# A change to a kernel

A Trainium2 kernel in raw Bass. Each change is traced through the code before it is run; then its result is given, and at the end why.

## The inputs

From the reference program:

~~~python
D_MODEL = 1024
BATCH = 1
SEQ = 512
DEPTH = 2
GRID_W = 64
CTX_LEN = 256
N_MIXERS = 2
N_CONV_LAYERS = (DEPTH + 1) // 2
N_ATTN_LAYERS = DEPTH // 2
CONV_WIDTH = 31
HEAD_DIM = 64
N_HEADS = D_MODEL // HEAD_DIM
N_KV_HEADS = N_HEADS // 4
GQA_GROUP = N_HEADS // N_KV_HEADS
QKV_DIM = (N_HEADS + 2 * N_KV_HEADS) * HEAD_DIM
WINDOW = 128
BLOCK = 128
ROPE_BASE = 10000.0
D_FF = 2816
FFN_CONV_WIDTH = 3
EPS = 1e-6
NEG = -1e30
DEPTH_2 = 1
MIX_WIDTH = D_MODEL
ATTN_HEADS = 6
ATTN_KV_HEADS = 2
ATTN_GROUP = ATTN_HEADS // ATTN_KV_HEADS
ATTN_WIDTH = ATTN_HEADS * HEAD_DIM
ATTN_KV_WIDTH = ATTN_KV_HEADS * HEAD_DIM
BLOCK_Q = 128
N_BUCKETS = 32
MAX_EXACT = N_BUCKETS // 2
MAX_DISTANCE = WINDOW
RWKV_HEADS = 6
RWKV_HEAD_DIM = 64
RWKV_WIDTH = RWKV_HEADS * RWKV_HEAD_DIM
D_DECAY_LORA = 32
D_AAA_LORA = 32
D_MV_LORA = 16
D_GATE_LORA = 64
RWKV_SHIFT_COLS = 3 * RWKV_WIDTH + D_DECAY_LORA + D_AAA_LORA + D_GATE_LORA
MEM_TOKENS = 256
MEM_HEADS = 4
CONV_WIDTH_2 = 3
def setup_inputs(seed=0):
    out = dict(first_inputs(seed))
    for name, value in second_inputs(seed + 1).items():
        if name != "x":
            out[name + "_2"] = value
    return out
def setup_inputs(seed=0):
    import zlib
    import numpy as np
    out = dict(_drawn_inputs(seed))
    spreads = {}
    factors = {'norm1_g': 3.09,
     'conv_b_pw1': 8.0,
     'conv_b_dw': 4.605,
     'conv_ln_g': 2.749,
     'conv_ln_b': 7.936,
     'conv_b_pw2': 4.519,
     'attn_sink': 64.0,
     'ffn_b_dw': 4.151,
     'attn_q_norm_2': 5.678,
     'attn_k_norm_2': 5.225,
     'attn_sinks_2': 41.488,
     'rwkv_w2_2': 8.394,
     'rwkv_k_k_2': 26.946,
     'rwkv_ln_b_2': 33.91,
     'mem_norm_g_2': 6.989,
     'mem_q_norm_2': 8.0,
     'mem_k_norm_2': 8.0,
     'conv_b_2': 11.91,
     'rel_bias_2': 4.381,
     'rwkv_a2_2': 3.026,
     'rwkv_k_a_2': 4.545,
     'rwkv_ln_w_2': 6.387,
     'ffn_norm_g_2': 2.743}
    for name, (base, spread) in spreads.items():
        noise = np.random.default_rng([zlib.crc32(name.encode()), seed]).standard_normal(out[name].shape)
        drawn = base * np.exp(spread * noise) if base else spread * noise
        out[name] = jnp.asarray(drawn.astype(out[name].dtype))
    for name, factor in factors.items():
        out[name] = (out[name] * factor).astype(out[name].dtype)
    return out
~~~

## The kernel

This version passes the check below. Parts that the changes do not touch are left out, as marked.

~~~python
from contextlib import ExitStack
import concourse.bass as bass
from concourse import mybir
import numpy as np
P = 128
D = 1024
KD = D // P
SEQ = 512
CTX = 256
TOK = SEQ + CTX
DFF = 2816
FT = DFF // P
HALF = FT // 2
HD = 64
# ... lines 15 to 32 left out
def done(n):
    return n + LEAD
# ... lines 35 to 69 left out
NORMS = ["n10", "ln", "n20", "n11", "n21"]
NN = {s: i for i, s in enumerate(NORMS)}
# ... lines 72 to 93 left out
    before = np.where(k >= q, 0.0, NEG).astype(np.float32)
    after = np.where(k <= q, 0.0, NEG).astype(np.float32)
# ... lines 96 to 120 left out
class Program:
    def __init__(self, nc, ctx, A):
        self.nc, self.A, self.ctx = nc, A, ctx
        base = -(-nc.sbuf_base // 64) * 64
        self.top = base
        def region(nbytes):
            at = self.top
            self.top += -(-nbytes // 64) * 64
            return at
        def at(name, offset, shape, dt=F32):
            return nc.alloc_sbuf_tensor_at(name, [P] + shape, dt, offset=offset)
# ... lines 132 to 135 left out
        self.x_hi = at("x_hi", r_x, [KD, TOK], F32R)
        self.x_lo = at("x_lo", r_x + KD * TOK * 4, [KD, TOK], F32R)
# ... lines 138 to 152 left out
        self.prm = at("prm", region(PT * P * 4), [PT * P])
        self.kb = at("kb", region(3 * P * 4), [3 * P])
        self.mods = at("mods", region(96 * 2 * 4), [96, 2])
        self.scg = at("scg", region(64 * 4), [2, 2, 2, KD])
        self.b2g1 = at("b2g1", region(16 * 4), [2, KD])
        self.sinks = at("sinks", region(24 * 4), [24])
        self.one = at("one", region(32), [8])
        self.pick = at("pick", region(32), [8])
        self.sm_max = at("sm_max", region(64), [4])
# ... lines 162 to 167 stand in the diff
        self.sk2 = at("sk2", region(64), [6, 2], F32R)
        self.omu = at("omu", region(64), [10])
        self.kn = at("kn", region(192), [2, 24])
        self.mod_rows_at = region(4 * 256 * 4)
        self.mod_rows = at("mod_rows", self.mod_rows_at, [4 * 256])
        r_s = region(8 * TOK * 4)
# ... lines 174 to 177 left out
        self.n_t = at("n_t", r_s + 2 * ln, [2, TOK])
        self.n_y = at("n_y", r_s + 4 * ln, [2, TOK])
# ... lines 180 to 209 left out
        def nxt(name, shape, dt=F32):
            nonlocal o
            t = at(name, o, shape, dt)
            o += int(np.prod(shape)) * 4
            return t
        self.kf = nxt("kf", [3 * P + 2 * SEQ + 2 * P])
        self.q2 = nxt("q2", [8, 2, SEQ], F32R)
        r_k = o
# ... lines 218 to 224 stand in the diff
        self.vt = at("vt", r_x + KD * TOK * 4, [KD, TOK])[:, 0:6, SEQ:TOK]
        self.qs = at("qs", r_s, [4, SEQ])
        o = self.mod_rows_at
        self.p1 = nxt("p1", [3, 648])
        self.pt1 = nxt("pt1", [2, 5 * 4 * P])
        assert o <= r_s + 8 * ln
        o = r_s
        self.p2 = nxt("p2", [3, 264])
        self.pt2 = nxt("pt2", [2, 2 * 6 * P])
        assert o <= r_s + 16 * 1024
        o = r_s + 16 * 1024
        self.bias_lo = nxt("bias_lo", [6, 2 * P], F32R)
        k2_lo = [nxt("k2_lo0", [SEQ], F32R), at("k2_lo1", self.mod_rows_at, [SEQ], F32R)]
# ... lines 238 to 250 left out
        self.bias = nxt("bias", [6, 2 * P], F32R)
# ... lines 252 to 287 left out
        self.at = at
        self.ps = ctx.enter_context(nc.psum_tensor("ps", [P, 4096], F32))
    def sem(self, name, counting=True):
        return self.ctx.enter_context(self.nc.semaphore(name))
    def pair(self, n, lo=0, hi=TOK):
        return self.ps[:, n * 1024 + lo:n * 1024 + hi]
# ... lines 294 to 308 left out
def build(nc, A, out, stop=None):
    with ExitStack() as ctx:
        build_in(nc, ctx, A, out, stop)
def build_in(nc, ctx, A, out, stop):
    M = Program(nc, ctx, A)
# ... lines 314 to 345 left out
    x_ready = sem("x_ready")
    h_ready = sem("h_ready")
# ... lines 348 to 353 left out
    half_t = sem("half_t")
    half_y = sem("half_y")
    half_x = sem("half_x")
# ... lines 357 to 379 left out
    att_m = sem("att_m")
# ... lines 381 to 388 left out
    fr_ready = sem("fr_ready")
# ... lines 390 to 392 left out
    k_lo = sem("k_lo")
# ... lines 394 to 426 left out
    def load_stream(sp, name):
# ... lines 428 to 443 left out
        for i in range(4 * full, n):
            if name == "qkv" and i == 2:
                sp.wait_ge(tile_done, done(Q0["qkv"]))
                sp.dma_start(M.kf[:, :], A["k_first"]).then_inc(s_kf, 16)
# ... lines 448 to 450 left out
    def low_stream(pool, name, first=0, last=None):
        K, q0 = ROWS_OF[name], Q0[name]
        n, full = N_CHUNKS[name], N_CHUNKS[name] // 4
        def one(it, u):
            slot = (q0 + u) % 2
            pool.wait_ge(hi_ready, done(q0 + 4 * it + u + 1))
            pool.tensor_tensor(M.w_lo[:, slot, 0:K * P], M.raw[:, slot, 0:K * P],
                               M.w_hi[:, slot, 0:K * P].bitcast(F32), ALU.subtract).then_inc(lo_ready, 1)
# ... lines 459 to 470 left out
    def high(act, name, it, u):
# ... lines 472 to 482 left out
        act.activation(M.w_hi[:, slot, 0:K * P], M.raw[:, slot, 0:K * P], ACT.Copy).then_inc(hi_ready, 1)
# ... lines 484 to 494 left out
    def tile_products(pe, name, u, t0, tn, k, at=None):
        K, q0 = ROWS_OF[name], Q0[name]
        slot, pair = (q0 + u) % 2, PW1_PAIR[u] if name == "pw1" else (q0 + u) % 4
# ... lines 498 to 500 left out
        at = t0 if at is None else at
# ... lines 502 to 514 left out
        for n, (t0, tn) in enumerate(segs):
# ... lines 516 to 521 left out
    def first_two(pe, name, segs, norm, between=None):
        for step in range(KD + LAG):
            for u, k in ((0, step), (1, step - LAG)):
                if not 0 <= k < KD:
                    continue
# ... lines 527 to 530 left out
                elif u == 0:
                    pe.wait_ge(x_ready, done(8 * NN[norm] + k + 1))
                for t0, tn in segs:
                    mm = tile_products(pe, name, u, t0, tn, k)
                if k == KD - 1:
# ... lines 536 to 549 stand in the diff
                        continue
                    if k == 0 and part == 0:
                        chunk_start(pe, name, 0, u)
                    if u == 0 and part == 0:
                        pe.wait_ge(half_x, done(8 * ni + k + 1))
                    elif u == 0:
                        pe.wait_ge(x_ready, done(8 * i + k + 1))
# ... lines 557 to 559 left out
    def last_two_halves(pe, name):
        norm = EARLY[name]
        at = {"pw2": (2, 7), "down01": (0, 5), "wo": (0, 5)}[name]
        for m, part in ((6, 0), (7, 0), (6, 1), (7, 1)):
            t0, t1 = PARTS[norm][part]
# ... lines 565 to 598 left out
        if norm in SPLIT:
# ... lines 600 to 612 left out
    def start_sp(sp):
        sp.dma_start(M.kb[:, :], A["k_base"]).then_inc(s_kb, 16)
# ... lines 615 to 632 left out
        sp.dma_start(M.sinks[:, 0:16], A["attn_sink"][0:1, :].to_broadcast([P, 16])).then_inc(s_cst, 16)
        sp.dma_start(M.sinks[:, 16:22], A["attn_sinks_2"][0:1, :].to_broadcast([P, 6])).then_inc(s_cst, 16)
    ada_src = A["ada_w"].rearrange("l (kt p) c -> p l kt c", p=P)
    def rows_load(act):
        act.dma_start(M.x_rows[:, 0:4, :], A["x"][0].rearrange("(t p) d -> p t d", p=P)).then_inc(s_rows, 16)
        act.dma_start(M.x_rows[:, 4:6, :], A["ctx"][0].rearrange("(t p) d -> p t d", p=P)).then_inc(s_rows, 16)
# ... lines 639 to 651 left out
    def pw1_sp(sp):
# ... lines 653 to 661 left out
        def pair(n):
            for t in (2 * n, 2 * n + 1):
                if t < REST:
                    ada_load(sp, t)
# ... lines 666 to 671 left out
        sp.wait_ge(x_ready, done(8))
# ... lines 673 to 705 left out
    def start_act(act):
        for k in range(KD):
            act.wait_ge(start_t, done(k + 1))
            act.activation(M.h[:, k, :], M.pair(k % 3), ACT.Copy).then_inc(start_c, 1)
# ... lines 710 to 727 left out
        at = mods_at(g) + n % 4 // 2 * P
# ... lines 729 to 756 left out
    def group_act(act, g, layer, column):
# ... lines 758 to 761 left out
        act.activation(rows_, M.ps[:, mods_at(g):mods_at(g) + 256], ACT.Copy).then_inc(mod_rows, 1)
# ... lines 763 to 765 left out
        at = layer * 6 * D + column
# ... lines 767 to 837 left out
    def scale_of(name, k, s):
        if name in ("n10", "n20", "n11", "n21"):
            l, w = int(name[2]), int(name[1]) - 1
            return M.scg[:, l, w, s, k:k + 1], M.mods[:, 48 * l + 24 * w + k, s:s + 1]
        if name == "ln":
            return M.col("conv_ln_g", k), M.col("conv_ln_b", k)
    NORM_W = {"n10": TOK, "ln": TOK, "n20": TOK, "n11": TOK, "n21": SEQ}
    NORM_Q = {"n10": 0, "ln": Q0["pw2"], "n20": Q0["up00"], "n11": Q0["qkv"], "n21": Q0["up10"]}
# ... lines 846 to 859 left out
    def norm_pair(name):
        return 1 if name == "n10" else (NORM_Q[name] + 2) % 4
    def norm_pe(pe, name):
        i, pair, w = NN[name], norm_pair(name), NORM_W[name]
        pe.wait_ge(evac, done(NORM_Q[name]))
        pe.wait_ge(sq_used, done(7 * i + 7))
        for t0, tn in (BOTH if w == TOK else LAT):
# ... lines 867 to 869 left out
    SPLIT = ["n20", "n11", "n21"]
    PARTS = {"n20": ((0, SEQ), (SEQ, TOK)), "n11": ((0, SEQ), (SEQ, TOK)), "n21": ((0, CTX), (CTX, SEQ))}
# ... lines 872 to 877 left out
        t0, t1 = PARTS[norm][part]
# ... lines 879 to 882 left out
        part = PIECES[n][1]
        return (0, NORM_W[name]) if part is None else PARTS[name][part]
    def wait_h(eng, name, k, part):
        if part == 0 and k >= 6:
            eng.wait_ge(half_h, done(2 * SPLIT.index(name) + k - 5))
        else:
            eng.wait_ge(h_ready, done(H[NORM_H[name]] - 8 + k + 1))
    def square_act(act, name, n):
        before = sums_before(name)
        t0, t1 = piece_cols(name, n)
        k = PIECES[n][0] if name in SPLIT else n
        if name in SPLIT:
            wait_h(act, name, k, PIECES[n][1])
            src = M.h[:, k, t0:t1]
        else:
            src = norm_source(act, name, k)
        if n == 0:
            act.wait_ge(x_ready, done(8 * NN[name]))
            if name == "n11":
                act.wait_ge(g_ready, done(HALF * 2))
            if name == "n21":
                act.wait_ge(att_x, done(16))
        if n >= 3:
            act.wait_ge(sq_used, done(before + n - 2))
        dst = M.n_sq[:, n % 2, t0:t1] if n else M.n_t[:, 0, t0:t1]
        act.activation(dst, src, ACT.Square).then_inc(sq_ready, 1)
    def add_square_dve(dve, name, n):
        if n == 0:
            return
        t0, t1 = piece_cols(name, n)
# ... lines 913 to 915 left out
        dve.tensor_tensor(M.n_t[:, 0, t0:t1], M.n_sq[:, n % 2, t0:t1], M.n_t[:, 0, t0:t1], ALU.add).then_inc(sq_used, 1)
    def half_sums(pe, norm, part):
        t0, t1 = PARTS[norm][part]
        nb, q = (t1 - t0) // P, NORM_Q[norm]
# ... lines 920 to 927 left out
        t0, t1 = PARTS[norm][part]
        return M.gate[0:(t1 - t0) // P, which, SEQ + part * P:SEQ + (part + 1) * P]
    def half_root_act(act, norm, part):
        t0, t1 = PARTS[norm][part]
        nb, q = (t1 - t0) // P, NORM_Q[norm]
        act.wait_ge(half_stat, done(2 * SPLIT.index(norm) + part + 1))
        act.activation(half_row(norm, part, 1), M.pair((q + part) % 4, SEQ, SEQ + P)[0:nb, :], ACT.Sqrt, scale=1.0 / D,
                       bias=M.one[0:nb, 0:1]).then_inc(half_sd, 1)
    def half_root_dve(dve, norm, part):
        dve.wait_ge(half_sd, done(2 * SPLIT.index(norm) + part + 1))
        dve.reciprocal(half_row(norm, part, 0), half_row(norm, part, 1)).then_inc(half_rt, 1)
    def half_roots(pe, norm, part):
        t0, t1 = PARTS[norm][part]
        nb = (t1 - t0) // P
        at = part_cols(norm, part)[0]
        pe.wait_ge(half_rt, done(2 * SPLIT.index(norm) + part + 1))
        if part == 0:
            pe.wait_ge(half_h, done(2 * SPLIT.index(norm) + 1))
        else:
            pe.wait_ge(evac, done(NORM_Q[norm] - 1))
        for b in range(nb):
# ... lines 949 to 977 stand in the diff
        square_act(act, norm, 5)
        own(7)
        square_act(act, norm, 6)
        square_act(act, norm, 7)
        own(8)
# ... lines 983 to 1000 stand in the diff
        add_square_dve(dve, norm, 5)
        own(7)
        add_square_dve(dve, norm, 6)
        add_square_dve(dve, norm, 7)
        own(8)
        half_root_dve(dve, norm, 0)
# ... lines 1007 to 1017 stand in the diff
        for k in range(KD):
            half_times_dve(dve, norm, 1, k)
            half_low_dve(dve, norm, 1 if k else 0, (k - 1) % KD)
        half_low_dve(dve, norm, 1, KD - 1)
    def root_table(act):
        act.activation(M.one[:, 7:8], eps_col, ACT.Sqrt)
    def early_act(act, stream, m):
        if stream in EARLY and m:
            square_act(act, EARLY[stream], m - 1)
        if stream == "down11":
            if m < KD:
                act.wait_ge(mem_t, done(m + 1))
                act.activation(M.h[:, m, SEQ:TOK], M.pair(m % 4, SEQ, SEQ + CTX), ACT.Copy).then_inc(mem_ready, 1)
# ... lines 1031 to 1043 left out
    class Deferred:
        def __init__(self, name, cols, gain, squares, hi, lo):
            self.cols, self.gain, self.squares = cols, gain, squares
            self.hi, self.lo = hi, lo
            self.high, self.x, self.sq, self.sum = (sem(f"{name}_{x}") for x in ("high", "x", "sq", "sum"))
# ... lines 1049 to 1056 left out
    def parts_act(act, X, k):
        t0, t1 = X.cols
# ... lines 1059 to 1067 left out
        act.activation(X.hi[:, k, :], M.h[:, k, t0:t1], ACT.Identity, scale=X.gain(k), bias=0.0).then_inc(X.high, 1)
# ... lines 1069 to 1074 left out
    def parts_dve(dve, X, k):
        t0, t1 = X.cols
        dve.wait_ge(X.high, done(k + 1))
        dve.scalar_tensor_tensor(out=X.lo[:, k, :], in0=M.h[:, k, t0:t1], scalar=X.gain(k),
                                 in1=X.hi[:, k, :].bitcast(F32), op0=ALU.mult, op1=ALU.subtract).then_inc(X.x, 1)
# ... lines 1080 to 1093 left out
    def memo_stats_pe(pe):
        pe.wait_ge(MEMO.sum, done(7))
        pe.wait_ge(evac, done(Q0["mem_kv"] - 1))
        pe.matmul(memo_ps(), ones, M.n_t[:, 0, SEQ:TOK], start=True, stop=True).then_inc(mix_stat, 1)
    def mix_stats_pe(pe):
# ... lines 1099 to 1102 left out
        pe.matmul(odd(3), ones, M.n_t[:, 1, 0:SEQ], start=True, stop=True).then_inc(mix_stat, 1)
    def memo_stats_act(act):
        act.wait_ge(mix_stat, done(1))
        act.activation(M.rm[:, :], memo_ps(), ACT.Sqrt, scale=1.0 / D, bias=eps_col).then_inc(mix_sd, 1)
    def mix_stats_act(act):
        act.wait_ge(mix_t, done(1))
        act.activation(M.rt0[:, :], M.rt0[:, :], ACT.Sqrt, scale=1.0 / D, bias=eps2_col).then_inc(mix_sd, 1)
        act.activation(M.r1[:, :], odd(2), ACT.Sqrt, scale=1.0 / D, bias=eps_col).then_inc(mix_sd, 1)
# ... lines 1111 to 1114 left out
    def mix_stats_dve(dve):
# ... lines 1116 to 1118 left out
        dve.tensor_tensor(M.rt0[:, :], odd(3), M.rt0[:, :], ALU.add).then_inc(mix_t, 1)
# ... lines 1120 to 1122 left out
    def ffn2_stats_pe(pe):
        pe.wait_ge(FFN2.sum, done(7))
        pe.matmul(odd_bank("up20", 2), ones, M.n_t[:, 0, 0:SEQ], start=True, stop=True).then_inc(ffn2_stat, 1)
    def ffn2_stats_act(act):
        act.wait_ge(ffn2_stat, done(1))
        act.activation(M.rt[:, :], odd_bank("up20", 2), ACT.Sqrt, scale=1.0 / D, bias=eps_col).then_inc(ffn2_sd, 1)
# ... lines 1129 to 1132 left out
    def norm_act(act, name):
        i, pair, w = NN[name], norm_pair(name), NORM_W[name]
# ... lines 1135 to 1144 left out
        for k in range(KD):
            act.wait_ge(t_ready, done(8 * i + k + 1))
            if k >= 2:
                act.wait_ge(x_ready, done(8 * i + k - 1))
# ... lines 1149 to 1152 left out
            for s, t0, t1 in norm_segs(name):
                scale, shift = scale_of(name, k, s)
                ins = act.activation(dst[:, t0:t1], M.n_t[:, k % 2, t0:t1], fn, scale=scale, bias=shift)
            act.drain()
            act.activation(M.x_hi[:, k, 0:w], M.n_y[:, k % 2, 0:w], ACT.Copy).then_inc(y_ready, 1)
    def norm_dve(dve, name):
        i, pair, w = NN[name], norm_pair(name), NORM_W[name]
# ... lines 1160 to 1162 left out
        dve.reciprocal(M.pair(pair, 0, w), M.n_y[:, 0, 0:w]).then_inc(rstd_ready, 1)
# ... lines 1164 to 1166 left out
        def low(k):
            dve.wait_ge(y_ready, done(8 * i + k + 1))
            dve.tensor_tensor(M.x_lo[:, k, 0:w], M.n_y[:, k % 2, 0:w], M.x_hi[:, k, 0:w].bitcast(F32),
                              ALU.subtract).then_inc(x_ready, 1)
        for k in range(KD):
            src = norm_source(dve, name, k)
            dve.tensor_tensor(M.n_t[:, k % 2, 0:w], M.pair(pair, 0, w), src, ALU.mult).then_inc(t_ready, 1)
# ... lines 1174 to 1195 left out
    def finish_pe(pe):
        pe.wait_ge(h_ready, done(H[h_count[order[-1]]]))
        pe.wait_ge(evac, done(q_end))
        pe.wait_ge(x_ready, done(8 * sum(st in NN for st in order)))
# ... lines 1200 to 1203 left out
    def finish_dve(dve):
        for t in range(SEQ // P):
            dve.wait_ge(out_t, done(t + 1))
            dve.tensor_copy(M.rows_out_t[:, t, :], M.pair(t, 0, D)).then_inc(out_c, 1)
# ... lines 1208 to 1212 left out
    M.rows_out_t = rows_out
# ... lines 1214 to 1218 left out
    DVE_TAPS = TAPS - PE_TAPS - POOL_TAPS
    NEXT_AT = 12
    def pw1_dve(dve):
# ... lines 1222 to 1233 left out
        for j in range(8):
            dve.wait_ge(v_ready, done(j + 1))
            dve.wait_ge(pe_taps, done(j + 1))
            for i in range(DVE_TAPS):
# ... lines 1238 to 1240 left out
                for n, (t0, t1, at) in enumerate(((0, SEQ, VLAT), (SEQ, TOK, VCTX))):
# ... lines 1242 to 1244 left out
                    step = (2 * DVE_TAPS + 1) * j + 2 * i + n
                    if i:
                        dve.wait_ge(tap_done, done(step - 1))
# ... lines 1248 to 1251 left out
            dve.tensor_tensor(M.pair(j % 2), M.pc[:, j % 2, :], M.pair(j % 2), ALU.add).then_inc(tap_done, 1)
    SUMS = POOL_TAPS - 1
    def tap_act(act, j, n):
# ... lines 1255 to 1264 left out
        for t0, t1, at in ((0, SEQ, VLAT), (SEQ, TOK, VCTX)):
            ins = act.activation(dst[:, t0:t1], M.vp[:, j % 3, at - PAD + tap:at - PAD + tap + t1 - t0], ACT.Identity,
                                 scale=M.prm[:, c:c + 1], bias=0.0)
# ... lines 1268 to 1275 left out
    def pw1_act(act):
        groups = 0
        def sigmoid(j):
# ... lines 1279 to 1281 left out
            act.activation(M.gate[:, j % 2, :], M.pair(2), ACT.Sigmoid,
                           bias=M.col("conv_b_pw1", j + 8)).then_inc(gate_ready, 1)
# ... lines 1284 to 1314 left out
    def copy_conv(act, j):
        pair = j % 2
        act.wait_ge(tap_done, done((2 * DVE_TAPS + 1) * (j + 1)))
        act.activation(M.cv[:, j, :], M.pair(pair), ACT.Identity, bias=M.col("conv_b_dw", j)).then_inc(cv_ready, 1)
# ... lines 1319 to 1321 left out
        pair = Q0["pw2"] % 4
        pe.wait_ge(evac, done(Q0["pw2"] - 4))
        pe.wait_ge(cv_sum, done(6))
        for t0, t1, half in ((0, 384, 0), (384, SEQ, 1), (SEQ, TOK, 1)):
# ... lines 1326 to 1328 left out
        for t0, tn in BOTH:
# ... lines 1330 to 1339 left out
    def cv_sum_pool(pool, j):
# ... lines 1341 to 1345 left out
        if j == 1:
            pool.tensor_tensor(M.cv_sum, halves(0), halves(1), ALU.add).then_inc(cv_sum, 1)
            return
        pool.wait_ge(cv_sum, done(j - 1))
        pool.tensor_tensor(M.cv_sum, M.cv_sum, halves(j), ALU.add).then_inc(cv_sum, 1)
# ... lines 1351 to 1369 left out
    def mean_dve(dve):
        pair = Q0["pw2"] % 4
        dve.wait_ge(mu_ready, done(1))
        for k in range(KD):
            dve.scalar_tensor_tensor(out=M.cv[:, k, :], in0=M.pair(pair), scalar=-1.0 / D, in1=M.cv[:, k, :],
                                     op0=ALU.mult, op1=ALU.add).then_inc(cv_cent, 1)
    def pw2_act(act):
        q0 = Q0["pw2"]
        def gains(m, parts):
            for s, (t0, tn) in parts:
                o = M.pair((q0 + m) % 4, t0, t0 + tn)
                ins = act.activation(o, o, ACT.Identity, scale=M.mods[:, 16 + m, s:s + 1],
                                     bias=M.b2g1[:, s, m:m + 1])
# ... lines 1383 to 1397 left out
    def pw2_dve(dve):
# ... lines 1399 to 1407 left out
        for m in range(6):
            dve.wait_ge(f_res, done(m + 1))
            dve.tensor_tensor(M.h[:, m, :], M.pair((q0 + m) % 4), M.h[:, m, :], ALU.add).then_inc(evac, 1)
# ... lines 1411 to 1421 left out
    def up_act(act, b, hf, w):
# ... lines 1423 to 1425 left out
        for i in range(2 * HALF):
# ... lines 1427 to 1437 left out
            for t, pr, dst in ((0, pa, M.f_a), (1, pb, M.f_b)):
                ins = act.activation(dst[:, slot, 0:w], M.pair(pr, 0, w), ACT.Identity,
                                     scale=ffn_cols(b, zero_tap, t, hf, j), bias=ffn_cols(b, None, t, hf, j))
# ... lines 1441 to 1446 left out
            act.activation(g_hi[:, bass.ds(j, 1), 0:w], M.pair(pb, 0, w), ACT.Copy).then_inc(ghi_ready, 1)
    def up_dve(dve, b, hf, w):
# ... lines 1449 to 1452 left out
        for it, u in chunks(dve, 2 * HALF):
# ... lines 1454 to 1481 left out
            dve.tensor_tensor(g_lo[:, bass.ds(j, 1), 0:w], M.pair(pb, 0, w),
                              g_hi[:, bass.ds(j, 1), 0:w].bitcast(F32), ALU.subtract).then_inc(g_ready, 1)
# ... lines 1484 to 1494 left out
    def piece_dve(dve, name, n, gain):
        m, part = PIECES[n]
        norm, q0 = EARLY[name], Q0[name]
        t0, t1 = PARTS[norm][part]
# ... lines 1499 to 1501 left out
        else:
            dve.wait_ge(half_tile, done(2 * SPLIT.index(norm) + m - 5))
# ... lines 1504 to 1508 left out
    def down_dve(dve, b, hf, w):
# ... lines 1510 to 1514 left out
        for m in range(8):
# ... lines 1516 to 1519 left out
            for s, (t0, tn) in enumerate(BOTH if w == TOK else LAT):
                o = M.h[:, m, t0:t0 + tn]
                src = M.pair((q0 + m) % 4, t0, t0 + tn)
                if b == 2:
                    dve.tensor_tensor(o, src, o, ALU.add)
                else:
                    dve.scalar_tensor_tensor(out=o, in0=src, scalar=M.mods[:, 48 * b + 40 + m, s:s + 1],
                                             in1=o, op0=ALU.mult, op1=ALU.add)
            dve.drain().then_inc(evac, 1)
            dve.drain().then_inc(h_ready, 1)
# ... lines 1530 to 1537 stand in the diff
            self.heads, self.products, self.acc, self.hi, self.lo = heads, products, acc, hi, lo
    SCALE = HD ** -0.5
    TURN_BANK, OUT_BANK = 4, 7
    TURN, VALUES, OUT_A, OUT_D, HIGH, LOW = 1, 2, 2, 3, 6, 7
    class Attention:
        def __init__(self, groups, p, pt, before):
            self.groups, self.p, self.pt = groups, p, pt
            self.units = [x for g in groups for x in g.heads]
            self.group_of = [n for n, g in enumerate(groups) for _ in g.heads]
            self.u0, self.g0, self.t0, self.ea0, self.ed0 = before
            self.turned, self.brought_a, self.brought_d, self.piece = [], [], [], []
            pieces, a, d = [], 0, 0
            for x in self.units:
                self.piece.append(len(pieces))
                for _, _, eng in x.parts:
                    a, d = a + (eng == "A"), d + (eng == "D")
                    pieces.append((eng, a if eng == "A" else d))
                self.turned.append(len(pieces))
                self.brought_a.append(a)
                self.brought_d.append(d)
            self.pieces = pieces
            self.last = [max(u for u, n in enumerate(self.group_of) if n == g) for g in range(len(groups))]
# ... lines 1560 to 1566 left out
    def att_pe(pe, X):
        n_u = len(X.units)
        def scores(u):
# ... lines 1570 to 1612 left out
    def bring_out(eng, copy, X, u, which, turned, brought):
        x, g = X.units[u], X.group_of[u]
        for m, (k0, nk, by) in enumerate(x.parts):
            if by != which:
                continue
# ... lines 1618 to 1622 left out
            copy(x.place(X.pt[:, g % 2, :])[:, k0 // P:(k0 + nk) // P, :],
                 M.ps[:, at:at + nk].rearrange("p (t k) -> p t k", k=P)).then_inc(brought, 1)
    def att_dve(dve, X):
        n_u = len(X.units)
        def negated(u):
            x, b = X.units[u], u % 4
# ... lines 1629 to 1638 stand in the diff
            dve.tensor_scalar(p, p, M.sm_rd[:, b:b + 1], None, ALU.mult).then_inc(att_n, 1)
        def low(g):
            grp = X.groups[g]
            dve.wait_ge(att_h, done(X.g0 + g + 1))
            dve.tensor_tensor(grp.lo, grp.acc, grp.hi.bitcast(F32), ALU.subtract).then_inc(att_x, 1)
        for u in range(n_u + LOW):
# ... lines 1645 to 1648 left out
            if 0 <= u - OUT_D < n_u:
                bring_out(dve, dve.tensor_copy, X, u - OUT_D, "D", att_t, att_ed)
            for g in X.groups_at(u, LOW):
                low(g)
    def att_act(act, X):
        n_u = len(X.units)
        def exps(u):
            x, b = X.units[u], u % 4
# ... lines 1657 to 1662 stand in the diff
        def copy(dst, src):
            return act.activation(dst, src, ACT.Copy)
        def high_part(g):
            grp = X.groups[g]
            act.wait_ge(att_o, done(X.g0 + g + 1))
            act.activation(grp.hi, grp.acc, ACT.Copy).then_inc(att_h, 1)
        for u in range(n_u + LOW):
            if u < n_u:
                exps(u)
            if 0 <= u - OUT_A < n_u:
                bring_out(act, copy, X, u - OUT_A, "A", att_t, att_ea)
            for g in X.groups_at(u, HIGH):
                high_part(g)
    kf_rot, kf_low, kf_high = (M.kf[:, i * P:(i + 1) * P] for i in range(3))
    kf_cos, kf_sin = M.kf[:, 3 * P:3 * P + SEQ], M.kf[:, 3 * P + SEQ:3 * P + 2 * SEQ]
    kf_mask = 3 * P + 2 * SEQ
    def qkv_segs(it, u):
        return LAT if not isinstance(it, int) or 4 * it + u < 8 else BOTH
    def qkv_act(act):
        q0 = Q0["qkv"]
        def split(n):
            act.wait_ge(q_sum, done(n + 1))
            act.activation(M.q2[0:HD, n, 0, :], rope_ps(n)[0:HD, :], ACT.Copy)
            act.activation(M.q2[HD:P, n, 1, :], rope_ps(n)[HD:P, :], ACT.Copy).then_inc(q_hi, 1)
        for n in range(12):
# ... lines 1688 to 1690 left out
            if n < 8:
                if n >= 4:
                    act.wait_ge(q_sum, done(n - 3))
                act.activation(M.qs[:, n % 4, :], M.pair(pr, 0, SEQ), ACT.Copy).then_inc(evac, 1)
            else:
                dst = (M.k_ if n < 10 else M.v_)[:, n % 2, :]
                act.activation(dst, M.pair(pr), ACT.Copy).then_inc(evac, 1)
# ... lines 1698 to 1706 stand in the diff
        return [M.qs[:, i % 4, :] for i in range(8)] + [M.k_[:, i, 0:SEQ] for i in range(2)]
    def rope_ps(n):
        return M.pair((Q0["qkv"] + n) % 4, SEQ, 2 * SEQ)
    def qkv_pe(pe):
        q0 = Q0["qkv"]
# ... lines 1712 to 1723 left out
        for n in range(12):
# ... lines 1725 to 1728 left out
            if n == 2:
                pe.wait_ge(x_ready, done(8 * (NN["n11"] + 1)))
            if 1 <= n <= 10:
                rotate(n - 1)
    def qkv_dve(dve):
        dve.wait_ge(s_kf, 16)
        def low(n):
            dve.wait_ge(q_hi, done(n + 1))
            dve.tensor_tensor(M.q2[HD:P, n, 0, :], rope_ps(n)[0:HD, :], M.q2[0:HD, n, 0, :].bitcast(F32), ALU.subtract)
            dve.tensor_tensor(M.q2[0:HD, n, 1, :], rope_ps(n)[HD:P, :], M.q2[HD:P, n, 1, :].bitcast(F32),
                              ALU.subtract).then_inc(q_lo, 1)
        for n, x in enumerate(rope_tiles()):
            dve.wait_ge(evac, done(Q0["qkv"] + n + 1))
            dve.tensor_tensor(M.gate[:, n % 2, 0:SEQ], x, kf_cos, ALU.mult)
            dve.wait_ge(rope_r, done(n + 1))
            dve.tensor_tensor(rope_ps(n), rope_ps(n), kf_sin, ALU.mult)
            dve.drain()
            if n < 8:
                dve.tensor_tensor(rope_ps(n), rope_ps(n), M.gate[:, n % 2, 0:SEQ], ALU.add).then_inc(q_sum, 1)
# ... lines 1748 to 1758 stand in the diff
    def prep_pe(pe):
        pe.wait_ge(evac, done(Q0["wo"]))
        pe.wait_ge(q_lo, done(8))
        def both_halves(g):
            if g == 0:
                pe.wait_ge(rope_c, done(2))
            if g >= 2:
                pe.wait_ge(k_lo, done(g - 1))
# ... lines 1767 to 1779 left out
    def prep_act(act):
        for g in range(4):
            act.wait_ge(turn_t, done(g + 1 + g // 2))
            act.activation(M.k_hi[:, g, :], M.pair(DUP_PAIR[g]), ACT.Copy).then_inc(turn_c, 1)
            if g == 1:
                act.wait_ge(turn_t, done(3))
                act.activation(M.vt, M.ps[:, 2048:2048 + 1536].rearrange("p (t c) -> p t c", c=256), ACT.Copy)\
                    .then_inc(turn_c, 1)
    def prep_dve(dve):
        for g in range(4):
            dve.wait_ge(turn_c, done(g + 1 + g // 2))
# ... lines 1791 to 1797 stand in the diff
            for i in range(4):
                lo, hi = max(i - 1, 0), min(i + 1, 3)
                nb = (hi - lo + 1) * P
                nk = CTX + nb
                heads = []
                for r in range(4):
                    q = M.q2[:, 2 * g + r // 2, r % 2, i * P:(i + 1) * P]
                    h = 4 * g + r
                    at = SEQ - nb
                    scores = [(at, nb, q, M.k_hi[:, g, lo * P:(hi + 1) * P], True),
                              (at, nb, q, M.k_lo[:, g, lo * P:(hi + 1) * P], False)]
                    if lo < i:
# ... lines 1810 to 1820 stand in the diff
                        for a in (0, 1):
                            yield (M.ps[a * HD:(a + 1) * HD, OUT_BANK * 512:OUT_BANK * 512 + 2 * P]
                                   .rearrange("p (c k) -> p c k", c=2),
                                   M.vt[:, t, g * HD:(g + 1) * HD], pt4[:, n, a::2, :], n == 0, n == len(tiles) - 1)
                t_ = slice(i * P, (i + 1) * P)
                out_.append(Group(heads, products,
                                  M.ps[:, OUT_BANK * 512:OUT_BANK * 512 + 2 * P].rearrange("p (c k) -> p c k", c=2),
                                  M.x_hi[:, 2 * g:2 * g + 2, t_], M.x_lo[:, 2 * g:2 * g + 2, t_]))
        return out_
    ATT1 = Attention(groups1(), M.p1, M.pt1, (0, 0, 0, 0, 0))
    def attn_pe(pe):
        pe.wait_ge(fr_ready, done(2))
        pe.wait_ge(turn_c, done(5))
        pe.wait_ge(k_lo, done(4))
# ... lines 1835 to 1840 stand in the diff
        def piece(n):
            m = PIECES[n][0]
            piece_dve(dve, "wo", n, M.mods[:, 48 + 16 + m, 0:1])
        for m in range(6):
            dve.wait_ge(tile_done, done(q0 + m + 1))
            o = M.h[:, m, 0:SEQ]
            dve.scalar_tensor_tensor(out=o, in0=M.pair((q0 + m) % 4, 0, SEQ), scalar=M.mods[:, 48 + 16 + m, 0:1],
                                     in1=o, op0=ALU.mult, op1=ALU.add).then_inc(evac, 1)
# ... lines 1849 to 1851 left out
    class Steps:
        def __init__(self, name, names):
            self.sem, self.names, self.next = sem(name), names, 0
        def after(self, eng, name):
            eng.wait_ge(self.sem, done(self.names.index(name) + 1))
# ... lines 1857 to 1912 left out
    def tables_act(act):
        act.wait_ge(tile_done, done(Q0["mem_kv"]))
        act.wait_ge(g_ready, done(4 * HALF))
        act.dma_start(M.ks[:, :], A["k_second"]).then_inc(s_k2, 16)
        act.dma_start(M.lw[0:32, :], A["rwkv_w2_2"][0]).then_inc(s_k2, 16)
        act.dma_start(M.lw[32:64, :], A["rwkv_a2_2"][0]).then_inc(s_k2, 16)
        act.dma_start(M.lw[64:128, :], A["rwkv_g2_2"][0]).then_inc(s_k2, 16)
        act.dma_start(M.w0b[:, :], A["rwkv_w0_2"][0:1, :].to_broadcast([P, 384])).then_inc(s_k2, 16)
        act.dma_start(M.hot[:, :], A["k_hot"]).then_inc(s_k2, 16)
        act.activation(M.relb[:, :], M.kb[:, P:P + 8], ACT.Copy)
        act.drain()
        act.dma_start(M.relb[0:32, 0:6], A["rel_bias_2"]).then_inc(s_k2, 16)
    def mem_load_act(act):
        act.wait_ge(x_ready, done(8 * (NN["n21"] + 1)))
        act.dma_start(M.m_rows[:, :, :], A["mem_2"][0].rearrange("(t p) d -> p t d", p=P)).then_inc(s_mem, 16)
# ... lines 1928 to 2043 left out
    def w_in_act(act):
# ... lines 2045 to 2048 left out
        for p in range(17):
            high(act, "w_in", p // 4, p % 4)
            if p == 0:
                act.activation(M.fr2[:, :], M.kb[:, 0:2 * P], ACT.Copy)
                S_S.mark(act.activation(M.sk2[:, :, :], M.sinks[:, 16:22].unsqueeze(2).to_broadcast([P, 6, 2]), ACT.Copy,
                                        scale=1.0 / (HD * SCALE)), "fr")
            if p >= SHIFTED_AT:
                V_S.after(act, f"y{p}")
                c = W_IN_ORDER[p]
                S_S.mark(act.activation(M.pj[:, c, :], M.pair((Q0["w_in"] + p) % 4, 0, SEQ), ACT.Identity,
                                        scale=M.omu[:, c - 5:c - 4], bias=0.0), f"os{p}")
# ... lines 2060 to 2090 left out
            if p == 15:
                T_S.after(act, "bias")
                for n in range(3):
                    ins = act.activation(M.bias[:, 2 * n:2 * n + 2, :], halves(odd(BIAS_BANK[n])), ACT.Copy,
                                         scale=1.0 / SCALE)
# ... lines 2096 to 2154 left out
    def groups2():
        out_ = []
        for i in range(4):
            lo = max(i - 1, 0)
            nb = (i - lo + 1) * P
            heads = []
            for hh in range(6):
                c, g = hh // 2, hh // 3
                def place(pt, hh=hh):
                    return pt.rearrange("p (t r k) -> p t r k", r=6, k=P)[:, :, hh, :]
                q = (q_a, q_b)[hh % 2](c, slice(0, P))[:, i // 2, i % 2 * P:(i % 2 + 1) * P]
                scores = [(0, nb, q, M.k2_hi[:, g, lo * P:(i + 1) * P], True),
# ... lines 2167 to 2186 left out
        for hh in range(4):
            rows_ = slice(HD * (hh % 2), HD * (hh % 2) + HD)
            heads = []
            for i in range(4):
                def place(pt, i=i):
# ... lines 2192 to 2370 left out
        at = (6 + hh % 2) * 512 + (hh // 2) * HD
# ... lines 2372 to 2374 left out
    def heads(ap, h=3):
# ... lines 2376 to 2400 left out
    def rw_pe(pe):
# ... lines 2402 to 2488 left out
        def state(n):
            S_S.after(pe, f"ub{n}")
            def place(hh):
# ... lines 2492 to 2552 left out
    def rw_act(act):
# ... lines 2554 to 2566 left out
        def turned(n):
            T_S.after(act, f"yt{n}")
            for c in C3:
                ins = act.activation(M.y1[:, c, :], bank(6, P, c * P), ACT.Identity,
                                     scale=M.col("rwkv_ln_w_2", c), bias=M.col("rwkv_ln_b_2", c))
# ... lines 2572 to 2602 left out
        for step in (deviation, turned, high_part):
# ... lines 2604 to 2690 left out
        for step in (state_and_variance, normed, gated, low_part):
# ... lines 2692 to 2708 left out
    M.n_param_dma = count_param_dmas()
# ... lines 2710 to 2901 left out
~~~

## The check

Each version is built for the chip and then run in the instruction-level simulator with its race detector on. The run must end, and the outputs must be finite and agree with the reference within bounds. A version can fail by a data race, a semaphore race, a deadlock, NaN or inf, wrong values, a read of memory that it has not written, or a refusal by the build. The simulator fills memory that was never written with NaN and refuses most reads of bytes that still belong to an earlier tile.

## Change 1, to the kernel above

~~~diff
--- before.py
+++ after.py
@@ -162,6 +162,7 @@
         self.sm_neg = at("sm_neg", region(64), [4])
         self.sm_sum = at("sm_sum", region(64), [4])
         self.sm_rd = at("sm_rd", region(64), [4])
+        self.sm_e = at("sm_e", region(64), [4])
         self.cend = at("cend", region(48 * 4), [4, 3, 4])
         self.gn = at("gn", region(6 * 6 * 4), [6, 6])
         self.fmg = at("fmg", region(32), [KD])
@@ -218,7 +219,7 @@
         self.k_hi = nxt("k_hi", [4, TOK], F32R)
         self.k_lo = nxt("k_lo", [4, TOK], F32R)
         self.fr = nxt("fr", [4 * P], F32R)
-        self.sk = nxt("sk", [16, 2], F32R)
+        self.nsk = nxt("nsk", [16])
         assert o <= r_g + 2 * HALF * TOK * 4, o - r_g
         self.v_ = at("v_", r_k + 2 * TOK * 4, [2, TOK])
         self.k_ = at("k_", r_k + 6 * TOK * 4, [2, TOK])
@@ -536,14 +537,14 @@
                     mm.then_inc(tile_done, 1)
                     if u == 0 and between:
                         between()
-    HALF_LAG = 4
+    HALF_LAG = 3
     def first_two_halves(pe, name, norm, count):
         i, ni = NN[norm], SPLIT.index(norm)
         for part, (t0, t1) in enumerate(PARTS[norm][:count]):
             for step in range(KD + HALF_LAG):
-                if part == 0 and step == 4:
+                if part == 0 and step == 2:
                     half_sums(pe, norm, 1)
-                if part == 0 and step == 7:
+                if part == 0 and step == 6:
                     half_roots(pe, norm, 1)
                 for u, k in ((0, step), (1, step - HALF_LAG)):
                     if not 0 <= k < KD:
@@ -949,29 +950,34 @@
             mm = pe.matmul(M.pair(norm_pair(norm), at + b * P, at + (b + 1) * P),
                            ident[0:nb, b:b + 1].to_broadcast([nb, P]), half_row(norm, part, 0), start=True, stop=True)
         mm.then_inc(half_back, 1)
+    def half_ps(norm, part, k):
+        t0, t1 = PARTS[norm][part]
+        return M.pair((NORM_Q[norm] + 3) % 4, k % 2 * SEQ, k % 2 * SEQ + t1 - t0)
+    def half_gain(norm, part, k):
+        return scale_of(norm, k, part if NORM_W[norm] == TOK else 0)
     def half_times_dve(dve, norm, part, k):
         t0, t1 = PARTS[norm][part]
         a, b = part_cols(norm, part)
         if k == 0:
             dve.wait_ge(half_back, done(2 * SPLIT.index(norm) + part + 1))
         wait_h(dve, norm, k, part)
-        dve.tensor_tensor(M.n_t[:, k % 2, t0:t1], M.pair(norm_pair(norm), a, b), M.h[:, k, t0:t1], ALU.mult)\
-            .then_inc(half_t, 1)
+        if part and k >= 2:
+            dve.wait_ge(x_ready, done(8 * NN[norm] + k - 1))
+        elif part or k >= 2:
+            dve.wait_ge(half_x, done(8 * SPLIT.index(norm) + (k + 7 if part else k - 1)))
+        dve.scalar_tensor_tensor(out=half_ps(norm, part, k), in0=M.h[:, k, t0:t1], scalar=half_gain(norm, part, k)[0],
+                                 in1=M.pair(norm_pair(norm), a, b), op0=ALU.mult, op1=ALU.mult).then_inc(half_t, 1)
     def half_low_dve(dve, norm, part, k):
         t0, t1 = PARTS[norm][part]
         dve.wait_ge(half_y, done(16 * SPLIT.index(norm) + 8 * part + k + 1))
-        dve.tensor_tensor(M.x_lo[:, k, t0:t1], M.n_y[:, k % 2, t0:t1], M.x_hi[:, k, t0:t1].bitcast(F32),
-                          ALU.subtract).then_inc(x_ready if part else half_x, 1)
-    def half_gain_act(act, norm, part, k):
+        dve.scalar_tensor_tensor(out=M.x_lo[:, k, t0:t1], in0=half_ps(norm, part, k), scalar=half_gain(norm, part, k)[1],
+                                 in1=M.x_hi[:, k, t0:t1].bitcast(F32), op0=ALU.add, op1=ALU.subtract)\
+            .then_inc(x_ready if part else half_x, 1)
+    def half_high_act(act, norm, part, k):
         t0, t1 = PARTS[norm][part]
-        i, ni = NN[norm], SPLIT.index(norm)
-        act.wait_ge(half_t, done(16 * ni + 8 * part + k + 1))
-        if k >= 2:
-            act.wait_ge(x_ready if part else half_x, done(8 * (i if part else ni) + k - 1))
-        scale, shift = scale_of(norm, k, part if NORM_W[norm] == TOK else 0)
-        act.activation(M.n_y[:, k % 2, t0:t1], M.n_t[:, k % 2, t0:t1], ACT.Identity, scale=scale, bias=shift)
-        act.drain()
-        act.activation(M.x_hi[:, k, t0:t1], M.n_y[:, k % 2, t0:t1], ACT.Copy).then_inc(half_y, 1)
+        act.wait_ge(half_t, done(16 * SPLIT.index(norm) + 8 * part + k + 1))
+        act.activation(M.x_hi[:, k, t0:t1], half_ps(norm, part, k), ACT.Identity, scale=1.0,
+                       bias=half_gain(norm, part, k)[1]).then_inc(half_y, 1)
     def tail_act(act, stream, own):
         norm = EARLY[stream]
         own(6)
@@ -983,18 +989,17 @@
         high(act, stream, 1, 2)
         half_root_act(act, norm, 0)
         square_act(act, norm, 8)
-        half_gain_act(act, norm, 0, 0)
+        half_high_act(act, norm, 0, 0)
         own(9)
-        half_gain_act(act, norm, 0, 1)
+        half_high_act(act, norm, 0, 1)
+        square_act(act, norm, 9)
         high(act, stream, 1, 3)
-        square_act(act, norm, 9)
-        half_gain_act(act, norm, 0, 2)
-        half_gain_act(act, norm, 0, 3)
+        half_high_act(act, norm, 0, 2)
         half_root_act(act, norm, 1)
-        for k in range(4, KD):
-            half_gain_act(act, norm, 0, k)
+        for k in range(3, KD):
+            half_high_act(act, norm, 0, k)
         for k in range(KD):
-            half_gain_act(act, norm, 1, k)
+            half_high_act(act, norm, 1, k)
     def tail_dve(dve, stream, own):
         norm = EARLY[stream]
         own(6)
@@ -1007,11 +1012,11 @@
         add_square_dve(dve, norm, 8)
         for k in range(KD):
             half_times_dve(dve, norm, 0, k)
-            if k:
-                half_low_dve(dve, norm, 0, k - 1)
+            if k == 0:
+                own(9)
+                continue
+            half_low_dve(dve, norm, 0, k - 1)
             if k == 1:
-                own(9)
-            if k == 2:
                 add_square_dve(dve, norm, 9)
             if k == 4:
                 half_root_dve(dve, norm, 1)
@@ -1530,8 +1535,8 @@
             early_dve(dve, name, m)
         early_dve(dve, name, 8)
     class Unit:
-        def __init__(self, scores, nk, parts, place, at=0):
-            self.scores, self.nk, self.at = scores, nk, at
+        def __init__(self, scores, nk, parts, place, at=0, sink=None):
+            self.scores, self.nk, self.at, self.sink = scores, nk, at, sink
             self.parts, self.place = parts, place
     class Group:
         def __init__(self, heads, products, acc, hi, lo):
@@ -1629,10 +1634,17 @@
             dve.wait_ge(att_s, done(X.u0 + u + 1))
             dve.tensor_reduce(M.sm_max[:, b:b + 1], M.pair(u % 2, x.at, x.at + x.nk), AX.X, ALU.max)
             dve.drain()
-            dve.tensor_scalar(M.sm_neg[:, b:b + 1], M.sm_max[:, b:b + 1], -SCALE, None, ALU.mult).then_inc(att_m, 1)
+            if x.sink:
+                dve.tensor_scalar(M.sm_neg[:, b:b + 1], M.sm_max[:, b:b + 1], -SCALE, x.sink[1], ALU.mult, ALU.min)\
+                    .then_inc(att_m, 1)
+            else:
+                dve.tensor_scalar(M.sm_neg[:, b:b + 1], M.sm_max[:, b:b + 1], -SCALE, None, ALU.mult).then_inc(att_m, 1)
         def inverse(u):
             x, b = X.units[u], u % 4
             dve.wait_ge(att_p, done(X.u0 + u + 1))
+            if x.sink:
+                dve.tensor_tensor(M.sm_sum[:, b:b + 1], M.sm_sum[:, b:b + 1], M.sm_e[:, b:b + 1], ALU.add)
+                dve.drain()
             dve.reciprocal(M.sm_rd[:, b:b + 1], M.sm_sum[:, b:b + 1])
             dve.drain()
             p = X.p[:, u % 3, 0:x.nk]
@@ -1657,6 +1669,8 @@
             act.wait_ge(att_m, done(X.u0 + u + 1))
             if u >= 3:
                 act.wait_ge(att_t, done(X.t0 + X.turned[u - 3]))
+            if x.sink:
+                act.activation(M.sm_e[:, b:b + 1], M.sm_neg[:, b:b + 1], ACT.Exp, scale=1.0, bias=x.sink[0])
             act.activation(X.p[:, u % 3, 0:x.nk], M.pair(u % 2, x.at, x.at + x.nk), ACT.Exp, scale=SCALE,
                            bias=M.sm_neg[:, b:b + 1], accum_out=M.sm_sum[:, b:b + 1])
             act.drain().then_inc(att_p, 1)
@@ -1698,9 +1712,7 @@
             if n == 4:
                 act.wait_ge(s_kf, 16)
                 act.activation(M.fr[:, 0:2 * P], M.kb[:, 0:2 * P], ACT.Copy)
-                act.activation(M.fr[:, 2 * P:4 * P], M.kf[:, kf_mask:kf_mask + 2 * P], ACT.Copy)
-                act.activation(M.sk[:, :, :], M.sinks[:, 0:16].unsqueeze(2).to_broadcast([P, 16, 2]), ACT.Copy,
-                               scale=1.0 / (HD * SCALE)).then_inc(fr_ready, 1)
+                act.activation(M.fr[:, 2 * P:4 * P], M.kf[:, kf_mask:kf_mask + 2 * P], ACT.Copy).then_inc(fr_ready, 1)
             if 2 <= n < 10:
                 split(n - 2)
     def rope_tiles():
@@ -1748,11 +1760,7 @@
             else:
                 dve.tensor_tensor(x, rope_ps(n), M.gate[:, n % 2, 0:SEQ], ALU.add).then_inc(rope_c, 1)
             if n == 5:
-                dve.wait_ge(fr_ready, done(1))
-                dve.scalar_tensor_tensor(out=M.sk[HD:P, :, :], in0=M.sinks[HD:P, 0:16].unsqueeze(2)
-                                         .to_broadcast([HD, 16, 2]), scalar=1.0 / (HD * SCALE),
-                                         in1=M.sk[HD:P, :, :].bitcast(F32), op0=ALU.mult, op1=ALU.subtract)\
-                    .then_inc(fr_ready, 1)
+                dve.tensor_scalar(M.nsk[:, :], M.sinks[:, 0:16], -1.0, None, ALU.mult).then_inc(fr_ready, 1)
             if 1 <= n <= 8:
                 low(n - 1)
     DUP_PAIR = (0, 1, 0, 1)
@@ -1791,7 +1799,7 @@
             dve.tensor_tensor(M.k_lo[:, g, :], M.pair(DUP_PAIR[g]), M.k_hi[:, g, :].bitcast(F32), ALU.subtract)\
                 .then_inc(k_lo, 1)
     def groups1():
-        eye_r, ones_r = M.fr[:, 0:P], M.fr[:, P:2 * P]
+        eye_r = M.fr[:, 0:P]
         before, after = M.fr[:, 2 * P:3 * P], M.fr[:, 3 * P:4 * P]
         out_ = []
         for g in range(4):
@@ -1810,11 +1818,11 @@
                         scores.append((at, P, eye_r, before, False))
                     if hi > i:
                         scores.append((SEQ - P, P, eye_r, after, False))
-                    scores += [(SEQ, CTX, q, M.k_hi[:, g, SEQ:TOK], True), (SEQ, CTX, q, M.k_lo[:, g, SEQ:TOK], False),
-                               (TOK, 2, ones_r, M.sk[:, h, :], True)]
+                    scores += [(SEQ, CTX, q, M.k_hi[:, g, SEQ:TOK], True), (SEQ, CTX, q, M.k_lo[:, g, SEQ:TOK], False)]
                     def place(pt, r=r):
                         return pt.rearrange("p (t r k) -> p t r k", r=4, k=P)[:, :, r, :]
-                    heads.append(Unit(scores, nk + 1, [(0, nb, "A"), (nb, CTX, "D")], place, at))
+                    heads.append(Unit(scores, nk, [(0, nb, "A"), (nb, CTX, "A")], place, at,
+                                      (M.sinks[:, h:h + 1], M.nsk[:, h:h + 1])))
                 def products(pt, g=g, tiles=list(range(lo, hi + 1)) + [4, 5]):
                     pt4 = pt.rearrange("p (t r k) -> p t r k", r=4, k=P)
                     for n, t in enumerate(tiles):
@@ -1835,6 +1843,7 @@
         att_pe(pe, ATT1)
     def attn_dve(dve):
         prep_dve(dve)
+        dve.wait_ge(fr_ready, done(2))
         att_dve(dve, ATT1)
     def wo_dve(dve):
         q0 = Q0["wo"]
~~~

### Trace

1. The diff in order.
 - `sm_e`: a new 64-byte SBUF region. `nsk` `[16]` fp32 replaces `sk` `[16, 2]` in the overlay.
 - `HALF_LAG` goes 4→3. `half_sums` for part 1 moves to step 2 and `half_roots` to step 6.
 - `half_times_dve` writes PSUM `half_ps` (pair (NORM_Q+3)%4, bank k%2) instead of `n_t`. `half_low_dve` and `half_high_act` read it; `n_y` and one ACT pass go.
 - `tail_act`/`tail_dve`: `own(9)`, `square_act 9`, `add_square_dve 9` and `half_root_act 1` move.
 - `Unit` gets `sink`. `negated`, `inverse` and `exps` handle it.
 - `fr_ready`: ACT's increment moves to the mask copy; DVE's goes on the `nsk` write, without its wait for `done(1)`.
 - `groups1`: the sink column goes, nk+1→nk, and the context piece goes D→A. `attn_dve` waits `fr_ready`.

2. Space. `sm_e` adds 64 bytes. `nsk` needs 64 bytes where `sk` needed 128, so that overlay's assert gets easier. The SBUF total cannot be formed from the printed lines.

3. Operand legality. `half_times_dve` has in0 `M.h` (SBUF), in1 the norm pair (PSUM), a [P,1] SBUF scalar and fp32 PSUM output. `half_low_dve` has in0 PSUM and in1 `x_hi` (SBUF). The Trainium skill (PSUM page) says a VectorE instruction may take at most one tensor input from PSUM; each takes one. Widths are 512, or 256, inside one bank.

4. Arithmetic. Before: gain·(rstd·h)+shift. Now `(h*scale)*rstd` in PSUM, `x_hi = Identity(ps*1+shift)` rounded, `x_lo = (ps + shift) - x_hi`. These match apart from rounding.

5. Is `half_ps` free at k = 0? Tiles 6 and 7 of the preceding stream, if it ends at NORM_Q, lie in pairs (Q+2)%4 and (Q+3)%4. Tile 7 part 0 is consumed by `own(7)`, earlier on DVE; k = 0 also waits `half_back`, which follows the squares of that piece. Tile 7 part 1 is consumed by `own(9)`, now placed after times(0) and before times(1), which writes the other bank. This fits part 1 living at column 512. For n20 that is its natural column. For n21, with parts (0,256) and (256,512), the placement is in left-out lines of `last_two_halves`. `half_roots` for part 0 waits for tile 6 part 0 before a `start=True` into that pair, consistent with separate banks but not proof.

6. Does times(1) overtake `own(9)`? `own(9)` reads the bank and times(1) writes it, both on VectorE. The Trainium skill (GPSIMD warning aside) describes VectorE as strict FIFO; its measured hazard is a later read seeing an earlier write stale, not a later write passing an earlier read. The order here is read then write. No semaphore between the two is printed, so a stricter detector remains a small risk.

7. Reuse of the two slots. times(2) waits `half_x` = 1, which is low(0,0); that low waited `half_y`, so ACT had read slot 0. At k = 4, `half_x` 3 is low(0,2). Part 1: k = 0 waits 7, low(0,6), already issued in the k = 7 trip; k = 1 waits 8, low(0,7), issued after times(1,0). times(1,2) waits `x_ready` +1, low(1,0). Each awaited instruction is earlier on DVE, so no self-deadlock. ACT on bank k%2 and DVE writing bank (k+1)%2 never coincide on one bank.

8. Who writes pair Q+3 next? Tiles 0 and 1 use Q and Q+1. In the two-part streams, PE passes `x_ready` 8i+8 for u = 0 before finishing, ahead of tile 3. In qkv, `if n == 2: pe.wait_ge(x_ready, ...)` precedes tile 3. The last low has by then read the pair.

9. Can the tail cycle? PE steps 0 and 1 need `half_x` 1 and 2, from low(0,0) and low(0,1), which need ACT's highs 0 and 1, both before `half_root_act`. `half_sums` at step 2 needs add 9, on DVE at k = 1. Square 9 needs `own(9)` on DVE, ahead of it, and its `sq_used` wait of before+7 is met by add 7. ACT high 2 needs times 2. `half_root_act 1` then needs step 2's sums, which need nothing later. DVE's low(0,3) at k = 4 needs high 3, after that root. `half_root_dve` follows, and `half_roots` at step 6 needs it; steps up to 5 need `half_x` 6, reached at k = 6 after the root at k = 4. No cycle.

10. Moving `square_act 9` before `high(act, stream, 1, 3)`: is that weight needed by tile 7? `own(7)` and `own(9)` already stood before that call, so it cannot carry the stream's own chunk 7 unless the earlier order hung; it looks like a prefetch. Its body is left out. With lag 3, u = 1 starts at step 3, after the sums, so PE waiting there does not block ACT.

11. DVE now reads `scg` and `mods` for gains. ACT read the same bytes with no wait of its own beyond `half_t`; `half_root_act` before it increments `half_sd`, DVE waits on that, and so what ACT had observed before the root reaches DVE before times(0). A wait inside left-out code stays unseen.

12. Sink algebra. Old: 64 rows of sink/(64·SCALE), high plus low, then scale SCALE gave sink. New: neg = min(-SCALE·max, -sink), e = exp(neg + sink), added to `sm_sum`. This is equal. Scores cover 128·(2 or 3)+256 columns from `at`, all written, and `nk` no longer counts the extra column, so nothing unwritten is reduced.

13. `sm_e` ordering. ACT writes after `att_m`; the drain's `att_p` covers it; DVE reads after `att_p`. The in-place add is followed by `dve.drain()` before the reciprocal. Slot u%4 is rewritten at u+4, after `att_t` for u+1, which follows the later normalisation on DVE. ATT2 units have `sink=None` and take the old branch.

14. `fr_ready`. Two engines increment. DVE's increment at n = 5 follows `evac` ≥ Q0+6, which ACT gives at n = 5, after its n = 4 mask copy in FIFO. So the increments are ordered, and both printed waits use 2. The same `evac` wait carries ACT's knowledge that `sinks` arrived. `nsk` is read after `dve.wait_ge(fr_ready, done(2))`.

15. Both pieces to ACT. `pieces`, `brought_a` and `brought_d` are computed from `parts`, so counts follow, with `brought_d` zero. ACT step u runs exps(u) then bring_out(u-2). If PE issues scores(u) ahead of turn(u-1), as the lag constants suggest, ACT never waits for a turn that waits on it. That body is left out.

16. Weighing. Every printed count and bank closes. The riskiest new access is times(1) writing tile 7's old bank; the line `own(9)` at `if k == 0` closes it. The residual risk is the n21 column placement and detector strictness for the same-engine pair. The forecast is a pass.

Verdict before the run: it passes the check (chance of passing: 77 in 100).

### Result

The version passed the check. It also gave the right result on a Trainium2 chip.

## Why change 1 passed

A near version failed with a data race:

~~~text
RaceCondition: Single-core race (core 0)
WRITE(ps) without proper synchronization with prior op READ(ps) which is DVE instruction #453, but this WRITE is only synchronized with DVE instructions through #452.
[cut]
~~~

From that version to this one:

~~~diff
--- before.py
+++ after.py
@@ -962,4 +962,8 @@
             dve.wait_ge(half_back, done(2 * SPLIT.index(norm) + part + 1))
         wait_h(dve, norm, k, part)
+        if part and k >= 2:
+            dve.wait_ge(x_ready, done(8 * NN[norm] + k - 1))
+        elif part or k >= 2:
+            dve.wait_ge(half_x, done(8 * SPLIT.index(norm) + (k + 7 if part else k - 1)))
         dve.scalar_tensor_tensor(out=half_ps(norm, part, k), in0=M.h[:, k, t0:t1], scalar=half_gain(norm, part, k)[0],
                                  in1=M.pair(norm_pair(norm), a, b), op0=ALU.mult, op1=ALU.mult).then_inc(half_t, 1)
~~~

The easiest place to break is the reuse of the two PSUM banks of `half_ps`, selected by `k % 2 * SEQ`. VectorE's `half_times_dve` for k writes the bank that VectorE's own `half_low_dve` for k-2 has just read. ACT's read is covered without the added lines: that low first waits `half_y`, which ACT increments after its read. What remains is VectorE's own read before its own write.

The added waits order it. In part 0 at k = 2, `half_x` must reach 1, the increment of low(0,0). In part 1, k = 0 and 1 wait `half_x` 7 and 8, which are low(0,6) and low(0,7); from k = 2, `x_ready` k-1 stands for low(1,k-2).

The near version differs only by lacking these four lines. Its message names a `WRITE(ps)` after a `READ(ps)` by DVE #453, with the write synchronised only through #452. The message does not name the writer. The added waits stand only before the write in `half_times_dve`, and they alone remove the fault, so the pair is a low's read and a later write of its bank. The deciding rule comes from the message and this diff together: the checker does not take VectorE's queue order as ordering a write after a read on the same engine. The near version was not run on a chip.

The trace in hindsight. The forecast was right. Step 7 decided it by recounting the waits, and its values hold. It credits them only with "so ACT had read slot 0" and no self-deadlock; their use for VectorE's own read goes unnamed.

Step 16 does not establish "`own(9)` at `if k == 0` closes it": as printed, that line gives issue order only, and the near run shows issue order alone did not satisfy the checker for a VectorE write after a VectorE read. The riskiest access was the `half_ps` slot reuse, closed by `half_x` and `x_ready`. Step 6 kept the checker's strictness open; the near run confirms it.

Steps 5, 6, 10 and 15 rested on left-out lines or guesses. The pass settles that the placement and order were acceptable there; what protects the `own(9)` pair is not printed.

To carry over. When a change makes one engine both write and read alternating PSUM slots, check that each rewrite is ordered after that engine's own last read of the slot, by a wait or an explicit drain, not only after the other engine's read.
